# A change to a kernel

A Trainium2 kernel in Tile. Each change is traced through the code before it is run; then its result is given, and at the end why.

## The inputs

From the reference program:

~~~python
D_MODEL = 1024
BATCH = 1
SEQ = 1024
DEPTH = 2
GRID_W = 64
CTX_LEN = 256
N_MIXERS = 4
W_GROUP = D_MODEL // N_MIXERS
HEAD_DIM = 64
SHORT_CONV = 3
GDN_HEADS = W_GROUP // HEAD_DIM
GDN_CHUNK = 64
HY_BANDS = 16
HY_EMB = 2 * HY_BANDS + 1
HY_HIDDEN = 64
HY_FILTER_INIT = 0.005
HG_HEADS = W_GROUP // HEAD_DIM
HG_DK = HEAD_DIM
HG_CHUNK = 64
DA_HEADS = W_GROUP // HEAD_DIM
DA_DK = HEAD_DIM // 2
Q_BLOCK = 128
ROPE_THETA = 10000.0
D_FF = 4 * D_MODEL
EPS = 1e-6
GDN_COLS = 4 * W_GROUP + 4 * GDN_HEADS
HY_COLS = 3 * W_GROUP
HG_COLS = 5 * W_GROUP
DA_COLS = 3 * W_GROUP
GROUP_COLS = (GDN_COLS, HY_COLS, HG_COLS, DA_COLS)
P_IN = GDN_COLS + HY_COLS + HG_COLS + DA_COLS
kernel_name = 'hybrid_parallel_heads_flow_block'
~~~

The reference program's inputs, by name, type and shape:

~~~text
x: float32 [1, 1024, 1024]
c: float32 [1, 1024]
ctx: float32 [1, 256, 1024]
c_ctx: float32 [1024]
mod_w: float32 [2, 1024, 6144]
mod_b: float32 [2, 6144]
ln1_w: float32 [2, 1024]
ln2_w: float32 [2, 1024]
w_in: float32 [2, 1024, 3856]
gdn_conv_w: float32 [2, 3, 768]
gdn_a_log: float32 [2, 2, 4]
gdn_dt_bias: float32 [2, 2, 4]
gdn_norm_w: float32 [2, 64]
hy_conv_w: float32 [2, 3, 768]
hy_w1: float32 [2, 33, 64]
hy_b1: float32 [2, 64]
hy_f1: float32 [2, 64]
hy_w2: float32 [2, 64, 64]
hy_b2: float32 [2, 64]
hy_f2: float32 [2, 64]
hy_w3: float32 [2, 64, 1024]
hy_decay: float32 [2, 2, 256]
hy_bias: float32 [2, 2, 256]
hg_lb_raw: float32 [2, 256]
hg_norm_w: float32 [2, 64]
da_q_norm: float32 [2, 32]
da_k_norm: float32 [2, 32]
da_lam: float32 [2, 4, 32]
da_subln: float32 [2, 64]
w_out: float32 [2, 1024, 1024]
mlp_w1: float32 [2, 1024, 4096]
mlp_w2: float32 [2, 4096, 1024]
~~~

## The kernel

This version passes the check below. Parts that the changes do not touch are left out, as marked.

~~~python
import math
from contextlib import ExitStack
import numpy as np
import concourse.bass as bass
import concourse.tile as tile
from concourse import mybir
F32 = mybir.dt.float32
F32R = mybir.dt.float32r
U32 = mybir.dt.uint32
AF = mybir.ActivationFunctionType
ALU = mybir.AluOpType
AX = mybir.AxisListType
PSUM = bass.MemoryType.PSUM
DRAM = bass.MemoryType.DRAM
D = 1024
SEQ = 1024
CTX = 256
T = SEQ + CTX
DEPTH = 2
NT = T // 128
NLT = SEQ // 128
# ... lines 22 to 28 stand in the diff
    [("gq", 0), ("gq", 1), ("gk", 0), ("gk", 1), ("gv", 0), ("gv", 1)]
    + [("hf", 0), ("hf", 1), ("hb", 0), ("hb", 1), ("hq", 0), ("hq", 1)]
    + [("dq", 0), ("dq", 1), ("dk", 0), ("dk", 1)]
    + [("yv", 0), ("yv", 1), ("y1", 0), ("y1", 1), ("y2", 0), ("y2", 1)]
)
CM_COL = {
    "gq": GDN0, "gk": GDN0 + 256, "gv": GDN0 + 512,
    "yv": HY0, "y1": HY0 + 256, "y2": HY0 + 512,
    "hq": HG0, "hf": HG0 + 512, "hb": HG0 + 768,
    "dq": DA0, "dk": DA0 + 256,
}
TM = [("z", GDN0 + 768, 272), ("i", HG0 + 256, 256), ("v", DA0 + 512, 256), ("og", HG0 + 1024, 256)]
SIN = (1.0, -0.1666666716337204, 0.008333333767950535, -0.00019841267203446478, 2.7556970962905325e-06, -2.5030837846884424e-08, 1.5418318011217735e-10)
def _blockdiag(a, n):
    out = np.zeros((a.shape[0] * n, a.shape[1] * n), np.float32)
    for i in range(n):
        out[i * a.shape[0]:(i + 1) * a.shape[0], i * a.shape[1]:(i + 1) * a.shape[1]] = a
    return out
def constants():
# ... lines 48 to 55 left out
    sel = np.zeros((128, 2))
# ... lines 57 to 88 left out
    for nm, n, R in (("l", SEQ, 4), ("c", CTX, 2)):
# ... lines 90 to 101 left out
        zs.append(z[perm].T)
        ts.append(-t01[perm].reshape(n // 128, 128).T)
# ... lines 104 to 107 left out
    row = np.repeat(np.arange(SEQ // 64, dtype=np.float32), 64)
    col = np.tile(np.arange(64, dtype=np.float32), SEQ // 64)
# ... lines 110 to 122 left out
def layouts(x, c, ctx, c_ctx, mod_w, mod_b, ln1_w, ln2_w, w_in, gdn_conv_w, gdn_a_log,
            gdn_dt_bias, gdn_norm_w, hy_conv_w, hy_w1, hy_b1, hy_f1, hy_w2, hy_b2, hy_f2,
            hy_w3, hy_decay, hy_bias, hg_lb_raw, hg_norm_w, da_q_norm, da_k_norm, da_lam,
            da_subln, w_out, mlp_w1, mlp_w2):
    o = {}
    L = DEPTH
    def chan(a, n):
# ... lines 130 to 136 stand in the diff
    tm = [w_in[:, :, a:a + w].reshape(L, KT, 128, w).transpose(0, 2, 1, 3).reshape(L, 128, KT * w) for _, a, w in TM]
    o["w_tm"] = np.concatenate(tm, axis=2)
    o["gcw"] = gdn_conv_w.reshape(L, 3, 6, 128).transpose(0, 3, 2, 1)
    o["ycw"] = hy_conv_w.reshape(L, 3, 6, 128).transpose(0, 3, 2, 1)
    o["gnw"] = np.broadcast_to(gdn_norm_w[:, None], (L, 128, 64))
    o["hnw"] = np.broadcast_to(hg_norm_w[:, None], (L, 128, 64))
    pcol = np.zeros((L, 128, 8), np.float32)
# ... lines 144 to 147 left out
    o["lam"] = np.broadcast_to(da_lam.reshape(L, 1, 128), (L, 128, 128))
    gp = np.zeros((L, 128, 16), np.float32)
    gp[:, :, :8] = gdn_a_log.reshape(L, 1, 8)
    gp[:, :, 8:] = gdn_dt_bias.reshape(L, 1, 8)
# ... lines 152 to 155 left out
    o["hyd"] = np.broadcast_to(hy_decay.reshape(L, 1, 512), (L, 128, 512))
    o["hysk"] = hy_bias.reshape(L, 4, 128).transpose(0, 2, 1)
    o["w_out"] = w_out.reshape(L, KT, 128, KT, 128).transpose(0, 3, 2, 1, 4).reshape(L, KT, 128, 1024)
    o["mlp_w1"] = mlp_w1.reshape(L, KT, 128, 32, 128).transpose(0, 3, 2, 1, 4).reshape(L, 32, 128, 1024)
    o["mlp_w2"] = mlp_w2.reshape(L, 8, 4, 128, KT, 128).transpose(0, 1, 4, 3, 2, 5).reshape(L, 8, KT, 128, 512)
    o["lbraw"] = hg_lb_raw.reshape(L, 2, 128).transpose(2, 0, 1)
    return {k: np.ascontiguousarray(v) for k, v in o.items()}
# ... lines 163 to 168 stand in the diff
        due += ratio * w
        while due > 0:
            n = next(fill, None)
            if n is None:
                due = -1e9
            else:
                due -= n
    if drain:
        run(fill)
class K:
    def __init__(self, tc, ins, outs, dbg=None, upto=None):
        self.tc, self.nc, self.i, self.o = tc, tc.nc, ins, outs
        self.dbg, self.upto = dbg, upto
        self.done = set()
        self.pending = None
    def split(self, hi, lo, src, hi_eng=None, lo_eng=None):
        nc = self.nc
        (hi_eng or nc.scalar.copy)(hi, src)
        (lo_eng or nc.gpsimd).tensor_tensor(lo, src, hi.bitcast(F32), ALU.subtract)
    def mm3(self, ps, wh, wl, xh, xl, start, stop):
        nc = self.nc
        nc.tensor.matmul(ps, wh, xh, start=start, stop=False)
        nc.tensor.matmul(ps, wh, xl, start=False, stop=False)
        nc.tensor.matmul(ps, wl, xh, start=False, stop=stop)
    def weight(self, src, cols=1024, n=2):
# ... lines 194 to 196 left out
        for a in range(0, cols, c):
            raw = self.wp.tile([128, 544], F32, tag="wraw", name="wraw", bufs=3)[:, :c]
# ... lines 199 to 204 left out
    def big(self, name="pbig"):
        return self.ps.tile([128, 512], F32, tag="big", name=name, bufs=self.nbig) if self.nbig else self.m(name)
    def aux(self, name="paux"):
        return self.m(name)
    def setup(self, es):
        nc, tc = self.nc, self.tc
        self.cp = es.enter_context(tc.tile_pool(name="const", bufs=1))
# ... lines 212 to 220 left out
        for i, v in enumerate((EPS, 64 * EPS)):
            self.eps[v] = self.cp.tile([128, 1], F32, tag=f"eps{i}", name=f"eps{i}")
            nc.vector.memset(self.eps[v], v)
    def dram(self, name, shape, dt=F32):
        return self.dp.tile(shape, dt, tag=name, name=name)
    def silu_small(self, pool, y, x):
        nc = self.nc
        t = pool.tile(list(x.shape), F32, tag="sil", name="sil")
        nc.vector.tensor_scalar_max(t, x, -40.0)
        nc.scalar.activation(t, t, AF.Exp, scale=-1.0)
        nc.scalar.activation(t, t, AF.Ln, bias=1.0)
        nc.scalar.activation(t, t, AF.Exp, scale=-1.0)
        nc.vector.tensor_mul(y, x, t)
    def mods_start(self):
        nc = self.nc
        self.cst = self.cp.tile([128, KT, 32], F32, tag="cst", name="cst")
        cv = self.cp.tile([128, KT, 2], F32, tag="cv", name="cv")
        nc.sync.dma_start(cv, self.i["cv"])
        nc.vector.memset(self.cst, 0.0)
        self.silu_small(self.cp, self.cst[:, :, 0:2], cv)
        self.Ms = []
        for l in range(DEPTH):
            vec = self.cp.tile([128, 64], F32, tag=f"vec{l}", name=f"vec{l}")
            nc.sync.dma_start(vec, self.i["vec"][l])
            m = self.cp.tile([128, 48, 2], F32, tag=f"mod{l}", name=f"mod{l}")
            A1 = self.cp.tile([128, KT, 2], F32, tag=f"A1{l}", name=f"A1{l}")
# ... lines 247 to 277 stand in the diff
            e = a + n
            v = 0 if a < SEQ else 1
            p = self.aux("pss")
            for k in range(KT):
                sq = tmp.tile([128, 512], F32, tag="sq", name="sq")[:, :n]
                nc.scalar.activation(sq, xs[k][:, a:e], AF.Square)
                j = k % 4
                nc.tensor.matmul(p[32 * j:32 * j + 32, :n], self.c["ones32"], sq, start=(k < 4), stop=(k >= 4))
            s4 = tmp.tile([128, 512], F32, tag="s4", name="s4", bufs=1)[:, :n]
            nc.vector.tensor_copy(s4, p[:, :n])
            p = self.aux("pmean")
            nc.tensor.matmul(p[:, :n], self.c["mean"], s4, start=True, stop=True)
            r = tmp.tile([128, 512], F32, tag="rinv", name="rinv", bufs=1)[:, :n]
            self.rsqrt(r, p[:, :n], s4, 1.0, EPS)
            for k in range(KT):
                t = tmp.tile([128, 512], F32, tag="nt", name="t")[:, :n]
# ... lines 294 to 300 stand in the diff
            if n in ("hf", "hb"):
                S["k" + n] = self.dram(f"k{n}_{l}", [128, 2, T])
                S["l" + n] = self.dram(f"l{n}_{l}", [128, T // 64, 2, 2, 64])
            elif n in ("dq", "dk"):
                S[n] = self.dram(f"{n}_{l}", [2, 128, 2, T])
            elif n[0] != "g":
                S[n] = self.dram(f"{n}_{l}", [128, 2, T])
        g = self.dram(f"g_{l}", [128, 6, T])
        S["gk"], S["gv"], S["gq"] = [g[:, 2 * j:2 * j + 2] for j in range(3)]
        for n in list(S):
            for i in range(2):
                S[n, i] = S[n][:, :, i] if n in ("lhf", "lhb", "dq", "dk") else S[n][:, i]
        S["g"] = g
        for n, a, w in TM:
            S[n] = self.dram(f"{n}_{l}", [128, NT, w])
        for k in range(KT):
            S["o", k] = self.dram(f"o{k}_{l}", [128, T])
    def project(self, l, tp, hh, hl, names):
# ... lines 319 to 325 stand in the diff
                    src = self.i["w_tm"][l, :, 4 * off * 2:4 * off * 2 + 8 * w]
                    units.append((name, w, src, 8 * w, 4))
                off += w
            for mi, (nm, i) in enumerate(CM):
                if nm == name:
# ... lines 331 to 336 stand in the diff
            if len(wt) == 4:
                yield from self.project_tok(l, tp, hh, hl, name, i, wt)
                continue
            toks = T if full or name in ("gk", "gv", "hf", "hb", "dk") else SEQ
            chunks = [(a, n) for a, n in CHUNKS if a < toks]
            u = tp.tile([128, T], F32, tag="u", name="u", bufs=2)
            for a, n in chunks:
                p = self.big("pproj")
                for k in range(KT):
                    wh, wl = wt[k // 4]
                    sl = slice(128 * (k % 4), 128 * (k % 4) + 128)
                    self.mm3(p[:, :n], wh[:, sl], wl[:, sl], hh[k][:, a:a + n], hl[k][:, a:a + n], k == 0, k == KT - 1)
                nc.scalar.copy(u[:, a:a + n], p[:, :n])
                yield n / 512
            self.flush()
            self.pending = lambda name=name, i=i, u=u, chunks=chunks: [
                getattr(self, "post_" + name[0])(l, tp, name, i, u, a, n) for a, n in chunks]
        self.flush()
    def flush(self):
        if self.pending:
            f, self.pending = self.pending, None
            f()
    def project_tok(self, l, tp, hh, hl, name, w, wt):
        nc, S = self.nc, self.S
        full = l < DEPTH - 1
        nt = NT if full or name in ("i", "v", "z") else NLT
        for t0 in range(0, nt, 2):
# ... lines 364 to 366 left out
            for t in range(t0, t1):
                p = self.big("pproj")
                sl = slice(128 * t, 128 * t + 128)
                for k in range(KT):
                    wh, wl = wt[k // 2]
                    b = (k % 2) * w
                    first, last = k == 0, k == KT - 1
# ... lines 374 to 379 left out
            def post(t0=t0, t1=t1, out=out, c0=c0):
                if name in ("z", "og") and c0 == 0:
                    y = self.e(tp, 2).rearrange("p (t c) -> p t c", t=2)
                    self.silu(tp, y, out[:, :, :256])
                    yv = y.rearrange("p t (h e) -> p (t h) e", e=64)
# ... lines 385 to 392 left out
    def e(self, tp, i, n=512):
        return tp.tile([128, 512], F32, tag=f"e{i}", name=f"e{i}", bufs=2 if i < 3 else 1)[:, :n]
# ... lines 395 to 401 left out
        nc.scalar.activation(t, t, AF.Exp, scale=-1.0)
        nc.scalar.activation(t, t, AF.Ln, bias=1.0)
        nc.scalar.activation(t, t, AF.Exp, scale=-1.0)
# ... lines 405 to 427 left out
        nc.scalar.activation(r, v, AF.Ln, scale=scale, bias=self.eps[scale * eps])
        nc.scalar.activation(r, r, AF.Exp, scale=-0.5)
# ... lines 430 to 445 left out
    def post_h(self, l, tp, name, i, u, a, n):
# ... lines 447 to 456 left out
        nc.scalar.activation(t, t, AF.Exp, scale=-1.0)
        nc.scalar.activation(t, t, AF.Ln, bias=1.0)
        key = self.e(tp, 2, n)
        nc.vector.scalar_tensor_tensor(key, u, 0.0, t, ALU.max, ALU.add)
        nc.scalar.activation(key, key, AF.Exp, scale=-1.0)
        ls = self.e(tp, 0, n)
# ... lines 463 to 478 left out
    def post_d(self, l, tp, name, i, u, a, n):
# ... lines 480 to 485 left out
        if a < SEQ:
            rc, rs = self.e(tp, 1, n), self.e(tp, 3, n)
# ... lines 488 to 495 left out
        hl = tp.tile([128, 2, 512], F32R, tag="lf", name="dhl", bufs=1)
        self.split(hl[:, 0, :n], hl[:, 1, :n], y, lo_eng=nc.vector)
        nc.sync.dma_start(self.S[name, i][:, :, a:a + n].rearrange("x p t -> p x t"), hl[:, :, :n].bitcast(F32))
    def gdn(self, l):
# ... lines 500 to 503 left out
        def pool(name, bufs):
            return tc.tile_pool(name=f"{name}{l}", bufs=bufs, reuse_waits="tile")
# ... lines 506 to 604 left out
                L = tp.tile([128, 2, 4, 64], F32, tag="L", name="L")
# ... lines 606 to 699 left out
        st = ss.enter_context(pool("gdns", 2))
# ... lines 701 to 726 left out
            wT = st.tile([128, 2, 128], F32, tag="wT", name="wT", bufs=5)
# ... lines 728 to 797 left out
    def hgrn(self, l):
# ... lines 799 to 802 left out
        def pool(name, bufs):
            return tc.tile_pool(name=f"{name}{l}", bufs=bufs, reuse_waits="tile")
# ... lines 805 to 830 left out
    def hg_tile(self, l, tp, d, si, ti, want, lmat, msk, o, A, Sb, seen):
        nc, S = self.nc, self.S
        tk = slice(128 * ti, 128 * ti + 128)
        nm = "hf" if d == 0 else "hb"
# ... lines 835 to 849 left out
        X = tp.tile([128, 8, 2, 128], F32, tag="E", name="X")
# ... lines 851 to 877 left out
        if want:
            s0, t0 = (0, 32) if d == 0 else (32, 0)
            ps = self.m2("psc").rearrange("p b (i m t) -> p (b i) m t", i=2, t=32)
# ... lines 881 to 905 left out
        for n in range(2):
            c = n if d == 0 else 1 - n
            r = slice(64 * c, 64 * c + 64)
            step = 2 * si + n
# ... lines 910 to 934 left out
    def attn(self, l):
# ... lines 936 to 938 left out
        scale = 32 ** -0.5
        lam_init = 0.8 - 0.6 * math.exp(-0.3 * l)
        es = ExitStack()
        gp = es.enter_context(tc.tile_pool(name=f"da{l}", bufs=1, reuse_waits="tile"))
        tp = es.enter_context(tc.tile_pool(name=f"dat{l}", bufs=2, reuse_waits="tile"))
# ... lines 944 to 947 left out
        nc.vector.tensor_reduce(le, lt, AX.X, ALU.add)
        nc.scalar.activation(le, le, AF.Exp)
# ... lines 950 to 954 left out
        vt = gp.tile([128, NT, 256], F32, tag="vt", name="vt")
# ... lines 956 to 958 left out
        def load(i, b):
            first = (i, b) == heads[0]
            out = ops[i, b] = []
            for j in range(2):
                r = slice(64 * b + 32 * j, 64 * b + 32 * j + 32)
                for nm, n in (("q", 128 * NQ), ("k", T)):
                    t = tp.tile([128, T], F32R, tag=f"{nm}{j}", name=f"{nm}{j}")[:, :n]
                    raw = t.bitcast(F32)
                    src = S["d" + nm, i]
# ... lines 968 to 977 stand in the diff
            lat = qi < NLT
# ... lines 979 to 1027 stand in the diff
            pav = self.m("pav")
            e0 = 128 * i + 64 * b
            for x in range(nk):
                for y in range(2):
                    nc.tensor.matmul(pav[64 * y:64 * y + 64, :128], vt[:, NT - nk + x, e0:e0 + 64], pair[y][0][:, x],
                                     start=(x == 0), stop=(x == nk - 1))
            rb = tp.tile([128, 2, 64], F32, tag="rb", name="rb")
            for y in range(2):
                nc.gpsimd.tensor_copy(rb[:, y], pair[y][1][:, 0:1].to_broadcast([128, 64]))
            pt = self.m("prb")
            nc.tensor.transpose(pt[:, :128], rb.rearrange("p b e -> p (b e)"), self.c["ident"])
            rT = tp.tile([128, 128], F32, tag="rT", name="rT")
            nc.scalar.copy(rT, pt[:, :128])
            nc.vector.tensor_mul(oT[:, 64 * q0:64 * q0 + 128], rT, pav[:, :128])
        def norm(i, b, oT):
            tn = 64 * NQ
            o = S["o", 6 + i][64 * b:64 * b + 64, :128 * NQ].rearrange("e (q y t) -> y e q t", y=2, t=128)
            for a in range(0, tn, 320):
                e = min(tn, a + 320)
                sq = tp.tile([128, 320], F32, tag="sq", name="sq", bufs=1)[:, :e - a]
                r = tp.tile([128, 320], F32, tag="r", name="r", bufs=1)[:, :e - a]
                nc.scalar.activation(sq, oT[:, a:e], AF.Square)
                p = self.m("pss")
                nc.tensor.matmul(p[:, :e - a], self.c["bones64"], sq, start=True, stop=True)
                self.rsqrt(r, p[:, :e - a], sq, 1.0 / 64, 64 * EPS)
                nc.vector.scalar_tensor_tensor(oT[:, a:e], oT[:, a:e], sw, r, ALU.mult, ALU.mult)
            for y in range(2):
                nc.sync.dma_start(o[y], oT[64 * y:64 * y + 64, :tn].rearrange("e (q t) -> e q t", t=128))
        load(*heads[0])
        todo, pair, oT = None, [], None
        for h, (i, b) in enumerate(heads):
            for qi in range(NQ):
                if qi == 2 and h + 1 < len(heads):
                    load(*heads[h + 1])
                cur = scores(i, b, qi)
                yield 0.4
                for f in ([todo] if todo else []):
                    yield from f()
# ... lines 1066 to 1073 stand in the diff
                        yield 0.6
                    if qi == NQ - 1:
                        norm(i, b, oT)
        yield from todo()
        es.close()
    def sin(self, tp, y, ps, b, f):
        nc = self.nc
        n = y.shape[1]
        V = nc.vector
        a, k, q, z = [tp.tile([128, 512], F32, tag=f"s{i}", name=f"s{i}")[:, :n] for i in range(4)]
        V.tensor_scalar(a, ps, b, f, ALU.add, ALU.mult)
        V.tensor_scalar(k, a, 1.0 / math.pi, 12582912.0, ALU.mult, ALU.add)
        V.tensor_scalar_add(k, k, -12582912.0)
        c1, c2 = 3.140625, 0.0009675025939941406
        for c in (c1, c2, math.pi - c1 - c2):
            V.scalar_tensor_tensor(a, k, -c, a, ALU.mult, ALU.add)
        nc.scalar.activation(z, a, AF.Square)
        V.tensor_scalar(q, k, 0.5, 12582912.0, ALU.mult, ALU.add)
        V.tensor_scalar(q, q, -12582912.0, 2.0, ALU.add, ALU.mult)
        nc.gpsimd.tensor_tensor(k, k, q, ALU.subtract)
        nc.gpsimd.tensor_tensor(k, k, k, ALU.mult)
        nc.gpsimd.tensor_scalar(k, k, -2.0, 1.0, ALU.mult, ALU.add)
# ... lines 1096 to 1098 left out
        for c in cs[-2:0:-1]:
            V.scalar_tensor_tensor(q, q, c, z, ALU.add, ALU.mult)
        V.scalar_tensor_tensor(y, q, cs[0], k, ALU.add, ALU.mult)
    def basis(self, pool, k, nm):
        a, R, n = (2, 4, 256) if nm == "l" else (1, 2, 128)
# ... lines 1104 to 1109 left out
    def filter_net(self):
        nc, tc = self.nc, self.tc
        self.KS = {}
        self.h2 = self.dram("hyh2", [128, T])
        with tc.tile_pool(name="filt", bufs=1, side="right", reuse_waits="tile") as fp, \
                tc.tile_pool(name="filtt", bufs=2, side="right", reuse_waits="tile") as tp:
            z = fp.tile([33, T], F32, tag="z", name="z")
            nc.sync.dma_start(z, self.i["c_hyz"])
            w1 = fp.tile([33, 128], F32, tag="w1", name="w1")
            w2 = fp.tile([128, 128], F32, tag="w2", name="w2")
            v = fp.tile([128, 4], F32, tag="v", name="v")
            nc.gpsimd.memset(w2, 0.0)
            for l in range(DEPTH):
                r = slice(64 * l, 64 * l + 64)
                nc.sync.dma_start(w1[:, r], self.i["hyw1"][l])
                nc.sync.dma_start(w2[r, r], self.i["hyw2"][l])
                nc.sync.dma_start(v[r], self.i["hyv"][l])
            for a, n in CHUNKS:
                p = self.m("pf1")
                nc.tensor.matmul(p[:, :n], w1, z[:, a:a + n], start=True, stop=True)
                h1 = tp.tile([128, 512], F32, tag="h1", name="h1")[:, :n]
                self.sin(tp, h1, p[:, :n], v[:, 1:2], v[:, 0:1])
                p = self.m("pf2")
                nc.tensor.matmul(p[:, :n], w2, h1, start=True, stop=True)
                h2 = tp.tile([128, 512], F32, tag="h2", name="h2")[:, :n]
                self.sin(tp, h2, p[:, :n], v[:, 3:4], v[:, 2:3])
                nc.sync.dma_start(self.h2[:, a:a + n], h2)
                yield 0.2
    def filters(self, l):
        nc, tc = self.nc, self.tc
        for nm in "lc"[:1 + (l < DEPTH - 1)]:
            a, R = (2, 4) if nm == "l" else (1, 2)
            self.KS[l, nm] = self.dram(f"ks{nm}{l}", [128, 2, a, R, 2, 256])
        with tc.tile_pool(name=f"flt{l}", bufs=1, side="right", reuse_waits="tile") as fp, \
                tc.tile_pool(name=f"fltt{l}", bufs=2, side="right", reuse_waits="tile") as tp:
# ... lines 1145 to 1150 left out
            for od in range(2):
# ... lines 1152 to 1159 left out
                for nm, t0, a, R in (("l", 0, 2, 4), ("c", 8, 1, 2)):
# ... lines 1161 to 1180 left out
                    for s in range(2):
                        for k in range(a):
                            X = tp.tile([128, 4, 256], F32, tag="X", name="X")
                            def pm(o0, o1, b0, b1, ri):
# ... lines 1185 to 1208 left out
    def hyena(self, l):
        nc, tc, S = self.nc, self.tc, self.S
        es = ExitStack()
        gp = es.enter_context(tc.tile_pool(name=f"hy{l}", bufs=1, side="right", reuse_waits="tile"))
# ... lines 1213 to 1215 left out
        for nm, tok0, n, a, R in (("c", SEQ, CTX, 1, 2), ("l", 0, SEQ, 2, 4)):
# ... lines 1217 to 1223 left out
            for od in range(2):
# ... lines 1225 to 1227 left out
                for ai in range(a):
                    for b0 in range(0, R, 2):
                        pt = self.m("put")
# ... lines 1231 to 1238 left out
                for k in range(a):
                    ks = gp.tile([128, 4, 2, 256], F32, tag="ks", name="ks")[:, :R]
                    nc.sync.dma_start(ks, self.KS[l, nm][:, od, k])
                    X = gp.tile([128, 4, 2, 256], F32, tag="X", name="X")[:, :R]
# ... lines 1243 to 1268 left out
                    yield 1
# ... lines 1270 to 1275 left out
                    if R == 2:
                        V.tensor_add(Z[:, 0], Y[:, 0], Y[:, 1])
                        V.tensor_sub(Z[:, 1], Y[:, 0], Y[:, 1])
                    else:
# ... lines 1280 to 1284 left out
                        c1, d1 = c[0][:, 1], c[1][:, 1]
                        G.tensor_add(Z[:, 0], c[0][:, 0], c[1][:, 0])
                        V.tensor_sub(Z[:, 2], c[0][:, 0], c[1][:, 0])
                        V.tensor_sub(Z[:, 1, 0], c1[:, 0], d1[:, 1])
                        V.tensor_add(Z[:, 1, 1], c1[:, 1], d1[:, 0])
                        V.tensor_add(Z[:, 3, 0], c1[:, 0], d1[:, 1])
# ... lines 1291 to 1297 stand in the diff
                                    nc.tensor.matmul(py[:, b - b0, :pn], Z[:, b, ri, 128 * i:128 * i + 128], bi[:, k, b, ri],
                                                     start=(ri == 0), stop=(ri == 1))
                            uv, xv = ph(u)[:, b0:b0 + 2], ph(xg)[:, b0:b0 + 2]
                            if k == 0:
                                V.scalar_tensor_tensor(uv, uv, sk[:, 2 * od + i:2 * od + i + 1], py[:, :, :pn], ALU.mult, ALU.add)
                            else:
                                V.tensor_add(uv, uv, py[:, :, :pn])
# ... lines 1305 to 1308 left out
                        yield 1
        es.close()
    def tail(self, l, xp):
        nc, tc, S = self.nc, self.tc, self.S
        full = l < DEPTH - 1
        toks = T if full else SEQ
        chunks = [(a, n) for a, n in CHUNKS if a < toks]
        M = self.Ms[l]
        with ExitStack() as es:
            hp = es.enter_context(tc.tile_pool(name=f"th{l}", bufs=1, reuse_waits="tile"))
            self.wp = es.enter_context(tc.tile_pool(name=f"tw{l}", bufs=2, reuse_waits="tile"))
            tp = es.enter_context(tc.tile_pool(name=f"tt{l}", bufs=2, reuse_waits="tile"))
            self.ps = es.enter_context(tc.tile_pool(name=f"psT{l}", bufs=1, space=PSUM, reuse_waits="tile"))
            self.nbig, self.nm, self.nw, self.lo_eng = 6, 2, 5, nc.gpsimd
            oh, ol = [], []
            for k in range(KT):
                hi = hp.tile([128, T], F32R, tag=f"h{k}", name=f"oh{k}")
# ... lines 1326 to 1328 left out
            for a, n in chunks:
                for k in range(KT):
                    raw = tp.tile([128, 512], F32, tag="raw", name="raw", bufs=4)[:, :n]
# ... lines 1332 to 1338 left out
            def product(wt, xh, xl, nk, done):
                for a, n in chunks:
                    p = self.big("pt")
                    for k in range(nk):
                        wh, wl = wt[k // 4]
                        sl = slice(128 * (k % 4), 128 * (k % 4) + 128)
                        self.mm3(p[:, :n], wh[:, sl], wl[:, sl], xh[k][:, a:a + n], xl[k][:, a:a + n], k == 0, k == nk - 1)
                    done(p[:, :n], a, n)
            def residual(m, G):
                def done(p, a, n):
# ... lines 1349 to 1355 left out
            with tc.tile_pool(name=f"tn{l}", bufs=2, reuse_waits="tile") as tmp:
                hh, hl = self.norm_mod(hp, tmp, x, M["A2"], M["B2"], toks, "")
            with tc.tile_pool(name=f"tf{l}", bufs=1, reuse_waits="tile") as fp:
                for blk in range(8):
                    fh = [fp.tile([128, T], F32R, tag=f"fh{j}", name=f"fh{j}") for j in range(4)]
                    fl = [fp.tile([128, T], F32R, tag=f"fl{j}", name=f"fl{j}") for j in range(4)]
                    for j in range(4):
                        def done(p, a, n):
                            f = tp.tile([128, 512], F32, tag="raw", name="f", bufs=4)[:, :n]
# ... lines 1365 to 1380 left out
    def finish_tok(self, l, st, o, gate, kt0, nt):
        nc = self.nc
        for t0 in range(0, nt, 2):
# ... lines 1384 to 1390 left out
            rs = st.tile([128, 2, 8], F32, tag="frs", name="frs", bufs=2)
# ... lines 1392 to 1397 left out
            pt = self.m("pfin")
# ... lines 1399 to 1406 left out
    def m(self, name):
        return self.ps.tile([128, 512], F32, tag="m", name=name, bufs=self.nm)
    def m2(self, name):
        return self.ps.tile([128, 2, 512], F32, tag="m2", name=name, bufs=1)
    def params(self, l):
        nc = self.nc
        P = self.P = {}
        def load(key, shape, src):
            t = self.cp.tile(shape, F32, tag=f"{key}", name=f"{key}{l}", bufs=1)
            nc.sync.dma_start(t, src)
            P[key] = t
            return t
# ... lines 1419 to 1427 left out
        if l > 0:
            raw = load("lbraw", [128, DEPTH, 2], self.i["lbraw"])
# ... lines 1430 to 1452 left out
    def run(self):
        nc, tc = self.nc, self.tc
        with ExitStack() as es:
            self.setup(es)
            self.mods_start()
            self.md = self.dram("md", [128, 2, NT, 4, 64])
            with tc.tile_pool(name="zero", bufs=1) as zp:
# ... lines 1460 to 1463 left out
            self.X = [self.i["xT"][k] for k in range(KT)]
            xr = xs = None
            for l in range(DEPTH):
                full = l < DEPTH - 1
                self.params(l)
                self.scratch(l)
                M = self.Ms[l]
                pool = lambda name, bufs=1, **k: tc.tile_pool(name=f"{name}{l}", bufs=bufs, reuse_waits="tile", **k)
                pa = ExitStack()
# ... lines 1473 to 1488 stand in the diff
                    rs.push(ls.pop_all())
# ... lines 1490 to 1517 stand in the diff
                if self.upto in ("da", "hy"):
                    return self.dump_scratch()
                xr = ExitStack()
                xp = xr.enter_context(tc.tile_pool(name=f"tx{l}", bufs=1, reuse_waits="tile"))
                xs = self.tail(l, xp)
                if self.upto in ("out", f"layer{l}"):
# ... lines 1524 to 1529 left out
    def dump_scratch(self):
        if self.dbg:
            for key, d in self.dbg.items():
                if key.startswith("S:"):
                    nm, ix = key[2:].split(",")
                    kk = (nm, int(ix)) if ix else nm
                    if kk in self.S and key not in self.done:
                        self.done.add(key)
                        self.nc.sync.dma_start(d, self.S[kk])
_OUT = ("yT", (KT, 128, SEQ))
def trace(tc, ins, outs, dbg=None, upto=None):
    k = K(tc, ins, outs, dbg, upto)
    k.run()
def kernel(**inputs):
    import concourse.bacc as _bacc
    from concourse.bass_utils import run_bass_kernel_spmd as _run
# ... lines 1546 to 1555 left out
~~~

## The check

Each version is built for the chip and then run in the instruction-level simulator with its race detector on. The run must end, and the outputs must be finite and agree with the reference within bounds. A version can fail by a data race, a semaphore race, a deadlock, NaN or inf, wrong values, a read of memory that it has not written, or a refusal by the build. The simulator fills memory that was never written with NaN and refuses most reads of bytes that still belong to an earlier tile. Tile gives a tile its slot at its first write; tiles of one tag take their slots in the order in which the code first writes them, while other ready work may be reordered; a deadlock over slots is found when the kernel is built.

## Change 1, to the kernel above

~~~diff
--- before.py
+++ after.py
@@ -22,7 +22,7 @@
 EPS = 1e-6
 KT = D // 128
 CHUNKS = [(0, 512), (512, 512), (1024, 256)]
-RD = [1.2, 0.8]
+RD, RM = [1.2, 1.0], [0.4, 0.8]
 LCHUNKS = [(0, 512), (512, 512)]
 GDN0, HY0, HG0, DA0 = 0, 1040, 1808, 3088
 CM = (
@@ -130,7 +130,7 @@
         return a.reshape(L, n, 128).transpose(0, 2, 1)
     o["xT"] = np.concatenate([x[0].T, ctx[0].T], axis=1).reshape(KT, 128, T)
     o["cv"] = np.stack([c[0], c_ctx], 1).reshape(KT, 128, 2).transpose(1, 0, 2)
-    o["mod_w"] = mod_w.reshape(L, KT, 128, 12, 512).transpose(0, 3, 1, 2, 4)
+    o["mod_w"] = mod_w.reshape(L, KT, 128, 48, 128).transpose(0, 3, 2, 1, 4)
     o["vec"] = np.concatenate([chan(mod_b, 48), chan(ln1_w, 8), chan(ln2_w, 8)], axis=2)
     cm = np.stack([w_in[:, :, CM_COL[n] + 128 * i:CM_COL[n] + 128 * i + 128] for n, i in CM], 1)
     o["w_cm"] = cm.reshape(L, len(CM), KT, 128, 128).transpose(0, 1, 3, 2, 4).reshape(L, len(CM), 128, 1024)
@@ -163,6 +163,24 @@
 def run(g):
     for _ in g:
         pass
+def weave(a, b, ratio):
+    due = 0.0
+    for w in a:
+        yield w
+        due += ratio * w
+        while due > 0:
+            n = next(b, None)
+            if n is None:
+                due = -1e9
+            else:
+                due -= n
+                yield n
+    yield from b
+def part(g):
+    for w in g:
+        if w < 0:
+            return
+        yield w
 def mix(lead, fill, ratio=1.0, drain=True):
     due = 0.0
     for w in lead:
@@ -247,31 +265,52 @@
             A2 = self.cp.tile([128, KT, 2], F32, tag=f"A2{l}", name=f"A2{l}")
             self.Ms.append(dict(vec=vec, m=m, A1=A1, B1=m[:, 0:8, :], G1=m[:, 16:24, :], A2=A2, B2=m[:, 24:32, :],
                                 G2=m[:, 40:48, :]))
-    def mods(self, l, ns, mp, bank):
+    def mods(self, l, ns, name, side, step=1):
         nc = self.nc
         M = self.Ms[l]
-        for n in ns:
-            w = mp.tile([128, KT, 512], F32, tag="modw", name="modw", bufs=2)
-            nc.sync.dma_start(w, self.i["mod_w"][l, n].rearrange("k p n -> p k n"))
-            pm = bank("pmod")
-            for k in range(KT):
-                j = k % 4
-                nc.tensor.matmul(pm[32 * j:32 * j + 32, :], self.cst[:, k, :], w[:, k], start=(k < 4), stop=(k >= 4))
-            rows = mp.tile([128, 512], F32, tag="modr", name="modr", bufs=1)
-            nc.vector.tensor_copy(rows, pm)
-            pT = bank("pmodT")
-            for q in range(4):
-                nc.tensor.matmul(pT[:, 2 * q:2 * q + 2], rows[:, 128 * q:128 * q + 128], self.c["sel"], start=True, stop=True)
-            nc.vector.tensor_tensor(M["m"][:, 4 * n:4 * n + 4], pT[:, :8].rearrange("p (c v) -> p c v", v=2),
-                                    M["vec"][:, 4 * n:4 * n + 4].unsqueeze(2).to_broadcast([128, 4, 2]), ALU.add)
-            for A, s, w in ((M["A1"], 8, 48), (M["A2"], 32, 56)):
-                if s + 4 == 4 * n:
-                    nc.vector.tensor_scalar(A, M["m"][:, s:s + 8, :], -0.5, -0.5, ALU.mult, ALU.add)
-                    nc.vector.tensor_mul(A, A, M["vec"][:, w:w + 8].unsqueeze(2).to_broadcast([128, KT, 2]))
+        with self.tc.tile_pool(name=name, bufs=2, side=side, reuse_waits="tile") as mp:
+            def load(n):
+                w = mp.tile([128, step, KT, 128], F32, tag="modw", name="modw")
+                nc.sync.dma_start(w, self.i["mod_w"][l, n:n + step].rearrange("n p k c -> p n k c"))
+                return w
+            ws = [load(n) for n in ns[:step + 1:step]]
+            def finish(n0, rows):
+                pT = self.big("pmodT")
+                for q in range(4):
+                    nc.tensor.matmul(pT[:, 2 * q:2 * q + 2], rows[:, q], self.c["sel"], start=True, stop=True)
+                nc.vector.tensor_tensor(M["m"][:, n0:n0 + 4], pT[:, :8].rearrange("p (c v) -> p c v", v=2),
+                                        M["vec"][:, n0:n0 + 4].unsqueeze(2).to_broadcast([128, 4, 2]), ALU.add)
+                for A, s, v in ((M["A1"], 8, 48), (M["A2"], 32, 56)):
+                    if n0 + 4 == s + 8:
+                        nc.vector.tensor_scalar(A, M["m"][:, s:s + 8, :], -0.5, -0.5, ALU.mult, ALU.add)
+                        nc.vector.tensor_mul(A, A, M["vec"][:, v:v + 8].unsqueeze(2).to_broadcast([128, KT, 2]))
+            done = None
+            for n0 in ns[::step]:
+                w = ws.pop(0)
+                pm = self.big("pmod")[:, :128 * step].rearrange("p (n c) -> p n c", n=step)
+                for k in range(KT):
+                    j = k % 4
+                    nc.tensor.matmul(pm[32 * j:32 * j + 32], self.cst[:, k, :], w[:, :, k], start=(k < 4), stop=(k >= 4))
+                if n0 + 2 * step <= ns[-1]:
+                    ws.append(load(n0 + 2 * step))
+                if done:
+                    finish(*done)
+                    done = None
+                if n0 % 4 == 0:
+                    rows = mp.tile([128, 4, 128], F32, tag="modr", name="modr", bufs=1)
+                nc.vector.tensor_copy(rows[:, n0 % 4:n0 % 4 + step], pm)
+                if (n0 + step) % 4 == 0:
+                    done = (n0 + step - 4, rows)
+                yield 0.7 * step
+            finish(*done)
     def norm_mod(self, pool, tmp, xs, A, B, toks, name):
+        hh, hl = self.norm_tiles(pool, name)
+        run(self.norm(tmp, xs, A, B, toks, hh, hl))
+        return [t[:, :toks] for t in hh], [t[:, :toks] for t in hl]
+    def norm_tiles(self, pool, name):
+        return [[pool.tile([128, T], F32R, tag=f"{name}{x}{k}", name=f"{name}{x}{k}") for k in range(KT)] for x in "hl"]
+    def norm(self, tmp, xs, A, B, toks, hh, hl):
         nc = self.nc
-        hh = [pool.tile([128, T], F32R, tag=f"{name}h{k}", name=f"{name}h{k}") for k in range(KT)]
-        hl = [pool.tile([128, T], F32R, tag=f"{name}l{k}", name=f"{name}l{k}") for k in range(KT)]
         for a, n in CHUNKS:
             if a >= toks:
                 continue
@@ -294,7 +333,7 @@
                 nc.vector.scalar_tensor_tensor(t, xs[k][:, a:e], A[:, k, v:v + 1], r, ALU.mult, ALU.mult)
                 nc.scalar.activation(hh[k][:, a:e], t, AF.Identity, bias=B[:, k, v:v + 1])
                 nc.vector.scalar_tensor_tensor(hl[k][:, a:e], t, B[:, k, v:v + 1], hh[k][:, a:e].bitcast(F32), ALU.add, ALU.subtract)
-        return [t[:, :toks] for t in hh], [t[:, :toks] for t in hl]
+                yield n / 512
     def scratch(self, l):
         S = self.S = {}
         for n in CM_COL:
@@ -319,7 +358,11 @@
         nc, S = self.nc, self.S
         full = l < DEPTH - 1
         units = []
+        stops = []
         for name in names:
+            if name is None:
+                stops.append(len(units))
+                continue
             off = 0
             for nm, _, w in TM:
                 if nm == name:
@@ -331,6 +374,9 @@
                     units.append((name, i, self.i["w_cm"][l, mi], 1024, 2))
         ws = [self.weight(*units[0][2:])]
         for ui, (name, i, *_) in enumerate(units):
+            if ui in stops:
+                self.flush()
+                yield -1
             if ui + 1 < len(units):
                 ws.append(self.weight(*units[ui + 1][2:]))
             wt = ws[ui]
@@ -968,10 +1014,7 @@
                     for x in range(2):
                         v = src[:, r, :n] if nm == "q" else src[x:x + 1, r, :n].to_broadcast([2, 32, n])
                         nc.sync.dma_start(raw[64 * x:64 * x + 64], v)
-                    if first:
-                        (nc.scalar.copy if nm == "q" else nc.vector.tensor_copy)(t, raw)
-                    else:
-                        nc.gpsimd.tensor_scalar_mul(t, raw, 1.0)
+                    (nc.vector.tensor_copy if first and nm == "q" else nc.scalar.copy)(t, raw)
                     out.append(t)
         def scores(i, b, qi):
             Q, Kt = ops[i, b][0::2], ops[i, b][1::2]
@@ -979,49 +1022,47 @@
             k0 = 0 if lat else SEQ
             n = T - k0
             sl = slice(128 * qi, 128 * qi + 128)
-            tl = self.ps.tile([128, 2, 256], F32, tag="tl", name="ptl", bufs=1)
-            A = []
-            mx = tp.tile([128, 4, 2], F32, tag="mx", name="mx", bufs=3)
-            sm = tp.tile([128, 4, 2], F32, tag="sm", name="sm", bufs=3)
+            mx = tp.tile([128, 2, 5], F32, tag="mx", name="mx", bufs=3)
+            sm = tp.tile([128, 2, 5], F32, tag="sm", name="sm", bufs=3)
+            p = [tp.tile([128, T], F32, tag=f"p{j}", name=f"p{j}")[:, :n] for j in range(2)]
+            cuts = list(range(k0, T, 512))
             for j in range(2):
-                nc.tensor.matmul(tl[:, j], Q[j][:, sl], Kt[j][:, SEQ:], start=True, stop=True)
+                A = []
+                for x, c in enumerate(cuts):
+                    e = min(c + 512, T)
+                    A.append(self.ps.tile([128, 512], F32, tag="s", name="psc", bufs=5)[:, :e - c])
+                    nc.tensor.matmul(A[x], Q[j][:, sl], Kt[j][:, c:e], start=True, stop=True)
+                for x in range(len(cuts)):
+                    nc.vector.tensor_reduce(mx[:, j, x:x + 1], A[x], AX.X, ALU.max)
+                if lat:
+                    nc.vector.tensor_reduce(mx[:, j, 3:4], mx[:, j, :3], AX.X, ALU.max)
+                nc.vector.tensor_scalar_mul(mx[:, j, 4:5], mx[:, j, 3:4] if lat else mx[:, j, 0:1], -scale)
+                for x, c in enumerate(cuts):
+                    nc.scalar.activation(p[j][:, c - k0:c - k0 + A[x].shape[1]], A[x], AF.Exp, scale=scale, bias=mx[:, j, 4:5],
+                                         accum_out=sm[:, j, x:x + 1])
+            return p, mx, sm, lat
+        def weights(p, mx, sm, lat):
+            st = sm[:, :, 0]
             if lat:
-                for j in range(2):
-                    A.append(self.ps.tile([128, 1024], F32, tag="s", name="psc", bufs=2))
-                    for c in (0, 512):
-                        nc.tensor.matmul(A[j][:, c:c + 512], Q[j][:, sl], Kt[j][:, c:c + 512], start=True, stop=True)
-            nc.vector.tensor_reduce(mx[:, 0], tl, AX.X, ALU.max)
-            p = [tp.tile([128, T], F32, tag=f"p{j}", name=f"p{j}")[:, :n] for j in range(2)]
-            for j in range(2):
-                if lat:
-                    nc.vector.tensor_reduce(mx[:, 1, j:j + 1], A[j], AX.X, ALU.max)
-                    nc.vector.tensor_scalar(mx[:, 2, j:j + 1], mx[:, 1, j:j + 1], mx[:, 0, j:j + 1], -scale, ALU.max, ALU.mult)
-                    nc.scalar.activation(p[j][:, :SEQ], A[j], AF.Exp, scale=scale, bias=mx[:, 2, j:j + 1], accum_out=sm[:, 1, j:j + 1])
-                else:
-                    nc.vector.tensor_scalar_mul(mx[:, 2, j:j + 1], mx[:, 0, j:j + 1], -scale)
-                nc.scalar.activation(p[j][:, n - CTX:], tl[:, j], AF.Exp, scale=scale, bias=mx[:, 2, j:j + 1],
-                                     accum_out=sm[:, 0, j:j + 1])
-            st = sm[:, 0]
-            if lat:
-                st = sm[:, 2]
-                nc.vector.tensor_add(st, sm[:, 0], sm[:, 1])
-            rs = sm[:, 3]
+                st = sm[:, :, 3]
+                nc.vector.tensor_reduce(st, sm[:, :, :3], AX.X, ALU.add)
+            rs = sm[:, :, 4]
             nc.vector.reciprocal(rs, st)
-            cc = mx[:, 3, 0:1]
+            cc = mx[:, 0, 0:1]
             nc.vector.scalar_tensor_tensor(cc, st[:, 0:1], nlam, rs[:, 1:2], ALU.mult, ALU.mult)
             w = p[1]
             nc.vector.scalar_tensor_tensor(w, w, cc, p[0], ALU.mult, ALU.add)
             return w, rs
         def turn(w):
             nk = w.shape[1] // 128
-            wT = tp.tile([128, NT, 128], F32, tag="wT", name="wT", bufs=4)
+            wT = tp.tile([128, NT, 128], F32, tag="wT", name="wT", bufs=3)
             for c in range(0, nk, 4):
                 m = min(4, nk - c)
                 pt = self.m("ptr")
                 for x in range(m):
                     nc.tensor.transpose(pt[:, 128 * x:128 * x + 128], w[:, 128 * (c + x):128 * (c + x) + 128], self.c["ident"])
                 dst = wT[:, c:c + m].rearrange("p c t -> p (c t)")
-                (nc.vector.tensor_copy if c == 8 else nc.scalar.copy)(dst, pt[:, :128 * m])
+                nc.scalar.copy(dst, pt[:, :128 * m])
             return wT
         def values(i, b, oT, q0, pair):
             nk = NT if q0 < NLT else NT - NLT
@@ -1066,8 +1107,10 @@
                 if qi == 0:
                     old, oT = oT, tp.tile([128, 64 * NT], F32, tag="oT", name="oT")
                 def todo(i=i, b=b, qi=qi, cur=cur, oT=oT):
-                    pair.append((turn(cur[0]), cur[1]))
-                    yield 0.3
+                    w, rs = weights(*cur)
+                    yield 0.2
+                    pair.append((turn(w), rs))
+                    yield 0.2
                     if qi % 2:
                         values(i, b, oT, qi - 1, pair)
                         pair.clear()
@@ -1291,7 +1334,7 @@
                         V.tensor_sub(Z[:, 3, 1], c1[:, 1], d1[:, 0])
                     for i in range(2):
                         ph = lambda t: t[:, i].rearrange("c (p r) -> c r p", r=R)
-                        for b0 in range(0, R, 2):
+                        for b0 in range(R - 2, -1, -2):
                             py = self.big("py").rearrange("p (b t) -> p b t", b=2)
                             for b in range(b0, b0 + 2):
                                 for ri in range(2):
@@ -1473,16 +1516,23 @@
                 self.ps = pa.enter_context(pool("psA", space=PSUM))
                 self.nbig, self.nm = 2, 4
                 with ExitStack() as ls:
-                    hp = ls.enter_context(pool("h", side="right"))
                     with pool("x") as xp, pool("nt", 2) as tmp:
                         if l == 0:
-                            with pool("mods", side="right") as mp:
-                                self.mods(0, range(4), mp, self.big)
-                                xs = [xp.tile([128, T], F32, tag=f"x{k}", name=f"x{k}") for k in range(KT)]
-                                for a, n in CHUNKS:
-                                    for k in range(KT):
-                                        nc.sync.dma_start(xs[k][:, a:a + n], self.X[k][:, a:a + n])
-                        hh, hl = self.norm_mod(hp, tmp, xs, M["A1"], M["B1"], T, "h")
+                            net = self.filter_net()
+                            next(net)
+                            first = self.mods(0, range(16), "mods0", "left", 4)
+                            next(first)
+                            xs = [xp.tile([128, T], F32, tag=f"x{k}", name=f"x{k}") for k in range(KT)]
+                            for a, n in CHUNKS:
+                                for k in range(KT):
+                                    nc.sync.dma_start(xs[k][:, a:a + n], self.X[k][:, a:a + n])
+                            mix(net, first)
+                        hp = ls.enter_context(pool("h", side="right"))
+                        hh, hl = self.norm_tiles(hp, "h")
+                        if l == 0:
+                            mix(self.norm(tmp, xs, M["A1"], M["B1"], T, hh, hl), self.filters(0))
+                        else:
+                            run(self.norm(tmp, xs, M["A1"], M["B1"], T, hh, hl))
                     if xr:
                         xr.close()
                     rs = ExitStack()
@@ -1490,28 +1540,25 @@
                     self.wp = rs.enter_context(pool("w", side="right"))
                     tp = rs.enter_context(pool("proj", side="right"))
                     self.nw, self.lo_eng = 5, nc.vector
-                    def project(*names):
-                        return self.project(l, tp, hh, hl, names)
-                    run(project("z", "gk", "gv", "gq"))
-                    mix(self.gdn(l), project("i", "hf", "hb", "hq", "og", "yv", "y1", "y2"))
+                    project = self.project(l, tp, hh, hl, ["z", "gk", "gv", "gq", None, "i", "hf", "hb", "hq", "og", "yv", "y1", "y2",
+                                                           None, "dk", "dq", "v"])
+                    run(part(project))
+                    mix(self.gdn(l), part(project))
                     def rest():
-                        yield from project("dk", "dq", "v")
+                        yield from project
                         rs.close()
                         if l == 0:
-                            yield from self.filter_net()
-                        yield from self.filters(l)
+                            yield from self.mods(0, range(16, 48), "mods1", "right", 2)
+                        else:
+                            yield from self.filters(l)
                     mix(self.hgrn(l), rest())
                 pa.close()
                 if self.upto in ("gdn", "hg"):
                     return self.dump_scratch()
                 def rest():
-                    yield from self.hyena(l)
-                    if l == 0:
-                        with tc.tile_pool(name="modp", bufs=1, side="right", reuse_waits="tile") as mp:
-                            for ll, ns in ((0, range(4, 12)), (1, range(12))):
-                                for n in ns:
-                                    self.mods(ll, [n], mp, self.big)
-                                    yield 1
+                    more = self.mods(1, range(16) if l == 0 else range(16, 48), f"mods{l + 2}", "right")
+                    next(more)
+                    yield from weave(self.hyena(l), more, RM[l])
                 with pool("psD", space=PSUM) as self.ps:
                     self.nbig, self.nm = 0, 3
                     mix(self.attn(l), rest(), RD[l])
~~~

### Trace

1. Hunks in order.
- `RD, RM`: attention fill ratio and a new weave ratio.
- `mod_w` layout becomes (L, 48, 128, KT, 128).
- `weave` and `part`: generator helpers.
- `mods`: becomes a generator with its own pool, tags `modw` (2 slots) and `modr` (1 slot), PSUM from `self.big`.
- `norm_mod`: split into `norm_tiles` and the generator `norm`.
- `project`: takes `None` markers and yields -1 there.
- `load`: rounding copies move engine.
- `scores`: tag `s` becomes 5 one-bank tiles, `tl` goes, `mx`/`sm` become [128,2,5].
- `weights`: new, run from `todo`; `wT` has 3 slots, not 4.
- Hyena `b0` runs backwards.
- `run`: filters move beside norm, mods are spread over three phases.

2. Layout. `mod_w.reshape(L, KT, 128, 48, 128).transpose(0, 3, 2, 1, 4)` has axes l, n, p, k, c. The load `self.i["mod_w"][l, n:n + step].rearrange("n p k c -> p n k c")` gives [128, step, 8, 128], the shape of `w`. Weight row 128k+p and column 128n+c land at `w[p, n, k, c]`, which `w[:, :, k]` with `self.cst[:, k, :]` needs.

3. Does the `mods` ring overrun two slots? With step 4 and `range(16)`, `ns[:5:4]` is 0, 4. Trip n0=0 pops block 0, runs its matmuls, then loads 8 (8 <= 15). Trip 4 loads 12; trip 8 tests 16 <= 15 and stops. Step 2 over 16..47 starts with 16, 18, and trip 42 loads 46. Step 1 starts with two blocks. Each third load follows the last reader of its slot in code order, so the wait is on earlier work.

4. Are `rows` and PSUM safe? With step 1, trips 0..3 fill rows 0..3 and `done = (0, rows)`. Trip 4 runs its matmuls, `finish(0, rows)`, and only then asks for new `rows`, so the single slot is free. With step 4 every trip follows that order. `pm` and `pmodT` are live together: two banks, `nbig` = 2 in psA. In psD `nbig` = 0, so they take two of three `m` slots. Both are consumed before the next yield.

5. Accumulation in `pm`: `start=(k < 4)` opens quadrant 32j once, and k = 4..7 adds to it. The Trainium skill states that the zero region is bank by 32-partition quadrant, so quadrant 1's start leaves quadrant 0's bits alone. All 128 rows are written before the copy. At step 4 the width is 512 fp32, exactly one bank.

6. Who writes the modulation before it is read? For l=0, blocks 0..15 are drained by `mix(net, first)` before `norm`. A1 needs `n0 + 4 == 16`, reached at n0=12 after 8..11. Blocks 16..47 run in `rest` beside hgrn and are drained before `tail`; A2 comes at n0=36. For l=1, `range(16)` runs beside attention of layer 0, before layer 1's norm; `range(16, 48)` runs beside attention of layer 1, before its tail. Nothing is missing.

7. `project` in parts. `stops` holds the unit index after `gq` and the one after `y2`. On -1, `part` returns, but the local name `project` still holds the generator, so it only pauses. `self.flush()` precedes -1, so the pending post of the last unit is emitted before `gdn` or `hgrn` starts. `ws[ui]` was prefetched in the previous unit, so the weight exists at resumption. The third stretch is exhausted by `yield from project` before `rs.close()`.

8. Scores, qi=0. `cuts` = [0, 512, 1024], widths 512, 512, 256. j=0 takes three `s` slots and j=1 takes two more; its third needs j=0's first, released by the Exp that the code issues before j=1. No later instruction is awaited. PSUM: 5 + 3 = 8 banks, full but no more. For a context query `cuts` = [1024], the width is 256 and `p` starts at column 0. Columns 0..2 of `mx` are written before the reduce into column 3, and column 4 is written before its use as bias.

9. Does `weights` read unwritten `sm`? The latent case sums `sm[:, :, :3]`, all three filled by `accum_out`, into column 3; the context case reads column 0. `rs` is column 4, shape [128,2]. `cc = mx[:, 0, 0:1]` overwrites a dead partial maximum. The map cell 0 is s0·nlam/s1, and w = p1·cc + p0, as before.

10. Deferred slots. `scores(1)` is issued before `todo(0)`, and `scores(2)` before `todo(1)`. `p0` has two slots: trip 2 needs trip 0's, whose last reader `turn` was issued in `todo(0)`. `sm` of trip 0 lives until `values` in `todo(1)`, so three are live and `bufs=3` holds; trip 3 follows the release. `wT` needs two at once and has three. NQ is even, so `pair` never carries over.

11. Rounding copies: ScalarE writes `t` from `raw` in place, a form the q copy of the first head already had. It is an SBUF operand, legal there.

12. Pool order. `mods0` opens on the left above `x` and `nt` and closes in `mix` before they do. `filt` closes on the right before `h` opens. Filters' pools sit above `h` and close inside the norm mix. In psD, `mods2` opens on the right before hyena's pool: could it close first? Remaining weight at l=0 is 15·0.7 = 10.5. Hyena's printed yields are 3 per (od, k): 6 + 12 = 18, giving 7.2 at ratio 0.4, so hyena ends first. At l=1 at most 18·0.8 = 14.4 faces 21.7. Further yields in the omitted hyena lines would narrow the first margin; those lines are left out.

13. Moved filters: `filter_net` finishes before `filters(0)`, so `self.h2` and `self.KS` exist; `params(0)` has run. PSUM tags are unchanged. Space: `h` is 16·5 = 80 KiB, `x` 40 KiB, `nt` about 12 KiB; the filter pools are mostly left out, so the total cannot be formed. Beside hyena, `mods2` adds 8 + 2 = 10 KiB and `wT` returns 5 KiB. The total there cannot be formed either.

14. Hyena order: R=4 visits b0 = 2, 0. Each trip touches phase slices `[:, b0:b0 + 2]` of `u` that the other does not, so reversing changes no printed value.

15. Weighing: no race, stale read or slot cycle follows from the printed lines. The riskiest new access is the deferred read of `p` and `sm` in `weights`, closed by `yield from f()` standing before the next `scores`. Residual doubt is SBUF space for the filters beside `h` and `x`, and the close order of `mods2`. The forecast is a pass.

Verdict before the run: it passes the check (chance of passing: 80 in 100).

### Result

The version passed the check.

## Why change 1 passed

A near version produced NaN or inf:

~~~text
NonfiniteError: g_0_144 has 16384 nan elements, 16.666666666666664%
~~~

From that version to this one (the hunks that bear on the fault; 9 others are left out):

~~~diff
--- before.py
+++ after.py
@@ -367,4 +376,5 @@
         for ui, (name, i, *_) in enumerate(units):
             if ui in stops:
+                self.flush()
                 yield -1
             if ui + 1 < len(units):
~~~

The riskiest place is the seam where `project` becomes one generator, paused by `yield -1`. Each channel unit emits its matmuls but defers its post: `self.pending = lambda ...`. A later `self.flush()` emits it. At the first marker the last unit, `gq` half 1, is still pending, and `mix(self.gdn(l), part(project))` starts `gdn`, which reads the scratch `g`. The new `self.flush()` before `yield -1` emits that post first. The rule comes from the code and the check: a DRAM read sees only writes traced before it, and unwritten bytes are NaN.

The near version lacks that line. Its message names `g_0_144` with 16384 NaN elements, 16.67%, so 98304 elements in all. `g` is `[128, 6, T]`, and 128·6·128 = 98304, with 128·128 = 16384: one of six planes over 128 tokens. That is likely `gq` half 1 in a read by `gdn`; those reading lines are left out. In the kernel before the change, each `project(*names)` call ran to its own closing `self.flush()`, and the call before `gdn` did so inside `run`, so nothing stayed pending when `gdn` started.

Elsewhere, `rows` is re-requested only after `finish(*done)`, and `yield from f()` precedes the next `scores`.

On a chip. No chip run of this version is shown, and a pass in the simulator leaves that open.

The trace in hindsight. The forecast was right. Step 7 decided it: it names the pending post of the last unit and the `self.flush()` before `yield -1`, the exact line whose absence gave the near version's NaN.

Step 10 is false in one place: "p0 has two slots: trip 2 needs trip 0's, whose last reader `turn`". The last reader of `p[0]` is the `scalar_tensor_tensor` in `weights`; `turn` reads `w`, which is `p[1]`. Both lie in `todo(0)`, so its conclusion stands. "NQ is even" rests on a left-out line.

The close order of `mods2` in step 12 and the space in step 13 rested on left-out lines; the pass settles both for the build. The other counts recompute.

To carry over. When a generator that defers its last write to a later step is split by pause markers, check that the deferred write is emitted before each pause whose follower reads it.
